# A change to a kernel

A Trainium2 kernel in Tile. Each change is traced through the code before it is run; then its result is given, and at the end why.

## The inputs

From the reference program:

~~~python
D_MODEL = 2048
BATCH = 1
SEQ = 256
DEPTH = 1
N_META = 16
HEAD_DIM = 128
FOX_HEADS = 8
SB_HEADS = 8
FOX_WIDTH = FOX_HEADS * HEAD_DIM
SB_WIDTH = SB_HEADS * HEAD_DIM
D_FF = 5632
Q_BLOCK = 128
RMS_EPS = 1e-6
FFN_RESIDUAL_WEIGHT = 0.5
FORGET_BIAS_INIT = 3.0
IN_SIZES = [FOX_WIDTH, FOX_WIDTH, FOX_WIDTH, FOX_HEADS,
            SB_WIDTH, SB_WIDTH, SB_WIDTH,
            D_MODEL, D_MODEL]
IN_PROJ_WIDTH = sum(IN_SIZES)
IN_SPLIT_POINTS = [int(v) for v in np.cumsum(IN_SIZES)[:-1]]
kernel_name = "hybrid_fox_stickbreak_macaron"
_drawn_inputs = setup_inputs
def setup_inputs(seed: int = 0) -> dict:
    key = jax.random.key(seed)
    ks = jax.random.split(key, 20)
    f32 = jnp.float32
    nrm = lambda k, shape, fan_in: jax.random.normal(k, shape, f32) * (fan_in ** -0.5)
    gain = lambda k, shape: 1.0 + 0.02 * jax.random.normal(k, shape, f32)
    return {
        "x": jax.random.normal(ks[0], (BATCH, SEQ, D_MODEL), f32),
        "meta_tokens": jax.random.normal(ks[1], (N_META, D_MODEL), f32),
        "ffn1_norm": gain(ks[2], (DEPTH, D_MODEL)),
        "ffn1_w_gate": nrm(ks[3], (DEPTH, D_MODEL, D_FF), D_MODEL),
        "ffn1_w_up": nrm(ks[4], (DEPTH, D_MODEL, D_FF), D_MODEL),
        "ffn1_w_down": nrm(ks[5], (DEPTH, D_FF, D_MODEL), D_FF),
        "mix_norm": gain(ks[6], (DEPTH, D_MODEL)),
        "w_in": nrm(ks[7], (DEPTH, D_MODEL, IN_PROJ_WIDTH), D_MODEL),
        "b_forget": FORGET_BIAS_INIT + 0.1 * jax.random.normal(ks[8], (DEPTH, FOX_HEADS), f32),
        "fox_q_norm": gain(ks[9], (DEPTH, FOX_HEADS, HEAD_DIM)),
        "fox_k_norm": gain(ks[10], (DEPTH, FOX_HEADS, HEAD_DIM)),
        "w_branch_fox": nrm(ks[11], (DEPTH, FOX_WIDTH, D_MODEL), FOX_WIDTH),
        "w_branch_sb": nrm(ks[12], (DEPTH, SB_WIDTH, D_MODEL), SB_WIDTH),
        "w_out": nrm(ks[13], (DEPTH, D_MODEL, D_MODEL), D_MODEL),
        "ffn2_norm": gain(ks[14], (DEPTH, D_MODEL)),
        "ffn2_w_gate": nrm(ks[15], (DEPTH, D_MODEL, D_FF), D_MODEL),
        "ffn2_w_up": nrm(ks[16], (DEPTH, D_MODEL, D_FF), D_MODEL),
        "ffn2_w_down": nrm(ks[17], (DEPTH, D_FF, D_MODEL), D_FF),
    }
def setup_inputs(seed=0):
    import zlib
    import numpy as np
    out = dict(_drawn_inputs(seed))
    spreads = {}
    factors = {'ffn1_norm': 6.221,
     'mix_norm': 5.869,
     'b_forget': 19.374,
     'fox_q_norm': 8.0,
     'fox_k_norm': 8.0,
     'ffn2_norm': 7.493}
    for name, (base, spread) in spreads.items():
        noise = np.random.default_rng([zlib.crc32(name.encode()), seed]).standard_normal(out[name].shape)
        drawn = base * np.exp(spread * noise) if base else spread * noise
        out[name] = __import__('jax').numpy.asarray(drawn.astype(out[name].dtype))
    for name, factor in factors.items():
        out[name] = (out[name] * factor).astype(out[name].dtype)
    return out
~~~

## The kernel

This version passes the check below. Parts that the changes do not touch are left out, as marked.

~~~python
from contextlib import ExitStack
import concourse.bass as bass
import concourse.tile as tile
from concourse import mybir
from concourse._compat import with_exitstack
from concourse.masks import make_identity
F32 = mybir.dt.float32
F32R = mybir.dt.float32r
AF = mybir.ActivationFunctionType
ALU = mybir.AluOpType
AX = mybir.AxisListType
PSUM = bass.MemoryType.PSUM
DRAM = bass.MemoryType.DRAM
P = 128
D = 2048
KT = D // P
DFF = 5632
FT = DFF // P
NR = 256
NM = 16
NT = NR + NM
HD = 128
EPS = 1e-6
NEG = -(2.0 ** 100)
SCALE = HD ** -0.5
LN_EXP = "natural_log_exp_and_others"
V_BUFS = 25
RAW_BUFS = 5
SPLIT_BUFS = 3
LOAD_AHEAD = 6
SECOND_AHEAD = 9
SUMS_PACE = 0.87
SUMS_FROM = 12
PRE_BUFS = 9
F_BUFS = 8
SPLIT_AHEAD = 2
class Block:
    def __init__(self, w, row0, kts, col0, cols, rhs, n, evac, by_token=False, before=None, stacked=0):
        self.stacked = stacked
        self.w, self.row0, self.kts, self.col0, self.cols = w, row0, kts, col0, cols
        self.rhs, self.n, self.evac, self.by_token, self.before = rhs, n, evac, by_token, before
@with_exitstack
def hybrid_layer(ctx: ExitStack, tc: tile.TileContext, x, meta_tokens, ffn1_norm, ffn1_w_gate, ffn1_w_up,
# ... lines 44 to 48 left out
    cp = ctx.enter_context(tc.tile_pool(name="const", bufs=1))
    phases = []
    def phase(title):
        if phases:
            phases.pop().release()
        if title:
            phases.append(tc.alloc_tile_pool(name=title, reuse_waits="tile"))
    vp = ctx.enter_context(tc.tile_pool(name="vals", bufs=V_BUFS))
    wp = ctx.enter_context(tc.tile_pool(name="weights", bufs=SPLIT_BUFS))
    tp = ctx.enter_context(tc.tile_pool(name="temps", bufs=1))
    psp = ctx.enter_context(tc.tile_pool(name="psum", bufs=8, space=PSUM))
    dp = ctx.enter_context(tc.tile_pool(name="scratch", bufs=1, space=DRAM))
    phase("sums")
    uid = [0]
    def name(tag):
        uid[0] += 1
        return f"{tag}_{uid[0]}"
    def slot(shape, dt):
        return vp.tile(shape, dt, tag="v", name=name("v"))
    def temp(shape, dt, tag, bufs=1):
        return tp.tile(shape, dt, tag=tag, name=name(tag), bufs=bufs)
    def ptile(shape, dt, tag, bufs=1):
        return phases[-1].tile(shape, dt, tag=tag, name=name(tag), bufs=bufs)
    def aux():
        return psp.tile([P, 512], F32, tag="ps", name=name("aux"))
    def const(shape, dt, tag):
        return cp.tile(shape, dt, tag=tag, name=tag)
    lanes = {k: [] for k in ("misc", "prep", "attend", "turn")}
    waits = dict.fromkeys(lanes, 0)
    def tick():
        for k, lane in lanes.items():
            if waits[k]:
                waits[k] -= 1
            while lane and not waits[k]:
                try:
                    waits[k] = next(lane[0]) or 1
                except StopIteration:
                    lane.pop(0)
    def drain(*which):
        while any(lanes[k] for k in which):
            tick()
# ... lines 90 to 99 left out
    def load_constants():
        for i, g in enumerate((ffn1_norm, mix_norm, ffn2_norm)):
            nc.gpsimd.dma_start(grow[16 * i:16 * i + 16, :], g.rearrange("o (k p) -> (o k) p", p=P))
        nc.gpsimd.dma_start(grow[48:56, :], fox_q_norm[0])
        nc.gpsimd.dma_start(grow[56:64, :], fox_k_norm[0])
        nc.gpsimd.dma_start(bfg[:], b_forget.rearrange("o h -> h o"))
    exps = []
    def tables():
        return tc.keep_in_program_order(act.preload_act_table_set(LN_EXP)).ins
# ... lines 109 to 111 left out
    def other_constants():
        yield 8
        g_ps = aux()
        pe.transpose(g_ps[:, :64], grow[:], ident[:64, :64])
        dve.tensor_copy(gcol[:], g_ps[:, :64])
        dve.tensor_scalar(gq[:], gcol[:, 48:56], SCALE, None, op0=ALU.mult)
        yield
    ac = {}
    def open_attention():
        phase("attention")
        for n in ("onesr", "urev", "urevm", "negone"):
            ac[n] = ptile([P, P], F32R, n)
        ac["smask"] = ptile([P, 2, NR], F32, "smask")
        ac["pw"] = ptile([P, 2, 384], F32, "pw")
        nc.gpsimd.memset(ac["pw"][:, :, NT:], 0.0)
        lanes["misc"].append(attention_constants())
    def attention_constants():
        tc.keep_in_program_order(dve.tensor_copy(ac["onesr"][:], ones[:]))
        tc.keep_in_program_order(dve.tensor_scalar(ac["negone"][:], ones[:], -1.0, None, op0=ALU.mult))
        nc.gpsimd.memset(ac["smask"][:], 0.0)
        strictly_before(ac["smask"], NEG)
# ... lines 133 to 149 left out
    def strictly_before(t, fill):
        for i in range(2):
            nc.gpsimd.affine_select(t[:, i, :], t[:, i, :], pattern=[[1, NR]], compare_op=ALU.is_gt,
                                    fill=fill, base=-128 * i, channel_multiplier=-1)
    def split(hi, lo, src):
        act.activation(hi, src, AF.Copy)
        dve.tensor_tensor(lo, src, hi.bitcast(F32), op=ALU.subtract)
    def rsqrt_newton(dst, y, half):
        dve.tensor_tensor(dst, y, y, op=ALU.mult)
        dve.tensor_tensor(dst, dst, half, op=ALU.mult)
        dve.scalar_tensor_tensor(dst, dst, 1.5, y, op0=ALU.add, op1=ALU.mult)
    def split_stacked(hi, lo, src, n, p0):
        act.activation(hi, src, AF.Copy)
        dve.tensor_tensor(lo[:, :n], src[:, :n], hi[:, :n].bitcast(F32), op=ALU.subtract)
        stack(hi[:, n:], src[:, n:], p0)
    def stack(hi, src, p0):
        ps = slice(p0, p0 + 32)
        dve.tensor_tensor(hi[ps], src[ps], hi[ps].bitcast(F32), op=ALU.subtract)
    def copies_of_meta(t, c):
        nc.gpsimd.memset(t[:, c + NM:c + P], 0.0)
        to = t[:, c + 32:c + 96].rearrange("p (a b) -> p a b", a=2)[:, :, :NM]
        nc.gpsimd.tensor_copy(to, t[:, c:c + NM].unsqueeze(1).to_broadcast([P, 2, NM]))
    def pair(t, k):
        return t[:, k % 2, 0, :], t[:, k % 2, 1, :]
    class Norm:
        def __init__(self, g0, n, wide=True):
            self.g0, self.n, self.wide = g0, n, wide
            self.parts = []
            self.acc = temp([P, NT], F32, "sqacc")
            self.done, self.then, self.lag = False, None, 11
            self.r = temp([P, NT], F32, "rbc", bufs=2) if wide else None
            self.rtok = temp([P, 2], F32, "rtok", bufs=2)
        def tile_of(self, kt):
            if kt % 2 == 0:
                self.parts.append(slot([P, 2, 2, self.n], F32R))
            return pair(self.parts[kt // 2], kt)
# ... lines 186 to 201 left out
        def finish(self):
            if self.wide:
                self.by_feature()
                yield 2
            self.by_token()
            self.done = True
            yield 1
            if self.then:
                yield from self.then()
        def by_token(self):
            ps = aux()
            for i in range(2):
                pe.matmul(ps[:, i:i + 1], self.acc[:, i * P:(i + 1) * P], ones[:, :1], start=True, stop=True)
            half = temp([P, 4], F32, "st", bufs=4)
            y = temp([P, 4], F32, "st", bufs=4)
            dve.tensor_scalar(half[:, :2], ps[:, :2], -0.5 / D, -0.5 * EPS, op0=ALU.mult, op1=ALU.add)
            with tc.issue_after(tables()):
                act.activation(y[:, :2], ps[:, :2], AF.Ln, scale=1.0 / D, bias=eps_c[:])
            act.activation(y[:, :2], y[:, :2], AF.Exp, scale=-0.5)
            rsqrt_newton(self.rtok[:], y[:, :2], half[:, :2])
        def by_feature(self):
            n, ps = self.n, aux()
            pe.matmul(ps[:, :n], ones[:], self.acc[:, :n], start=True, stop=True)
            y = temp([P, NT], F32, "sq", bufs=2)[:, :n]
            half = temp([P, NT], F32, "half")[:, :n]
            with tc.issue_after(tables()):
                act.activation(y, ps[:, :n], AF.Ln, scale=1.0 / D, bias=eps_c[:])
            act.activation(y, y, AF.Exp, scale=-0.5)
            dve.tensor_scalar(half, ps[:, :n], -0.5 / D, -0.5 * EPS, op0=ALU.mult, op1=ALU.add)
            rsqrt_newton(self.r[:, :n], y, half)
        def rhs(self, kt):
            return self.parts[kt // 2][:, kt % 2, :, :]
        def close_up(self, c):
            t = self.parts[c][:].rearrange("p k m t -> p (k m t)")[:, :4 * NR]
            t = t.rearrange("p (k m t) -> p k m t", k=2, m=2)
            act.activation(t, self.parts[c][:, :, :, :NR].bitcast(F32), AF.Copy)
            self.parts[c] = t
    res = [slot([P, 4, NT], F32) for _ in range(4)]
    def resid(kt):
        return res[kt // 4][:, kt % 4, :]
    kept = [dp.tile([P, 4 * NT], F32, tag=f"res{c}", name=f"res{c}") for c in range(4)]
    def put_by(c):
        nc.sync.dma_start(kept[c][:], res[c][:].rearrange("p j t -> p (j t)"))
        res[c] = None
    def fetch(c):
        res[c] = slot([P, 4, NT], F32)
        nc.sync.dma_start(res[c][:].rearrange("p j t -> p (j t)"), kept[c][:])
# ... lines 249 to 257 left out
    def load_x(c):
        t = slot([P, 2, 256], F32)
        q = nc.sync.dma_start(t[:], x[0][:, c * 256:(c + 1) * 256].rearrange("(t p) d -> p t d", p=P))
        xs.append(t)
        return q
    META = ((0, 2, 96, 0), (2, 8, 0, 0), (8, 16, 0, 1))
    def load_meta(i, engine):
        k0, k1, p0, h = META[i]
        return engine.dma_start(ms[p0:p0 + (k1 - k0) * NM, h, :],
                                meta_tokens[:, k0 * P:k1 * P].rearrange("t (k p) -> k t p", p=P))
    def warm_up(n):
        p = aux()
        for i in range(n):
            pe.matmul(p[:, :P], warm, warm, start=True, stop=True)
    def first_gains():
        g_ps = aux()
        pe.transpose(g_ps[:, :16], grow1[:], ident[:16, :16])
        dve.tensor_copy(gcol1[:], g_ps[:, :16])
    def first_meta(p, i):
        k0, k1, p0, h = META[i]
        rows = slice(p0, p0 + (k1 - k0) * NM)
        pe.transpose(p[:, k0 * NM:k1 * NM], ms[rows, h, :], ident[rows, rows])
        ks = slice(k0, k1)
        t = p[:, :2 * P].rearrange("p (k t) -> p k t", t=NM)[:, ks, :]
        g = gcol1[:][:, ks].unsqueeze(2).to_broadcast([P, k1 - k0, NM])
        dve.tensor_tensor(mgain[:, ks, :], t, g, op=ALU.mult)
    def first_transposes(c, between=None):
        ps = [aux(), aux()]
        for i in range(2):
            for j in range(2):
                pe.transpose(ps[i][:, j * P:(j + 1) * P], xs[c][:, j, i * P:(i + 1) * P], ident[:])
            if between and i == 0:
                between()
        return ps
    def first_parts(kt, p):
        hi, lo = norm1.tile_of(kt)
        g = gcol1[:, kt:kt + 1]
        act.activation(hi[:, :NR], p[:, :NR], AF.Copy, scale=g)
        if kt == 0:
            high_half(0)
            first_meta_parts(0)
        dve.scalar_tensor_tensor(lo[:, :NR], p[:, :NR], g, hi[:, :NR].bitcast(F32), op0=ALU.mult, op1=ALU.subtract)
    def first_meta_parts(c):
        t = norm1.parts[c]
        src = mgain[:, 2 * c:2 * c + 2, :]
        hi, lo = t[:, :, 0, NR:], t[:, :, 1, NR:]
        dve.tensor_copy(hi, src)
        dve.tensor_tensor(lo, src, hi.bitcast(F32), op=ALU.subtract)
    def first_residual(c, ps):
        for i in range(2):
            dve.tensor_copy(resid(2 * c + i)[:, :NR], ps[i][:, :NR])
    def first_norm(c, then=None):
        ps = first_transposes(c)
        if then:
            then()
        for i in range(2):
            first_parts(2 * c + i, ps[i])
        first_meta_parts(c)
        split_unit(c)
        first_residual(c, ps)
        for i in {1: (0, 1), 4: (4, 5), 5: (6,), 6: (7,), 7: ()}.get(c, (c,)):
            first_squares(i)
        if c == 2:
            meta_squares()
    def first_start():
        warm_up(4)
        first_gains()
        m = aux()
        ps = first_transposes(0, lambda: first_meta(m, 0))
        pe.transpose(m[:, 2 * P:3 * P], warm, ident[:])
        first_parts(0, ps[0])
        low_half(0)
        first_parts(1, ps[1])
        split_half(0, 1)
        first_products(0)
        first_meta(m, 1)
        first_residual(0, ps)
        first_products(1)
        first_norm(1)
        raws.pop(0)
        halves.pop(0)
        def rest():
            first_meta(m, 2)
            dve.tensor_copy(mraw, m[:, :2 * P].rearrange("p (k t) -> p k t", t=NM))
            for c in range(4):
                nc.gpsimd.tensor_copy(res[c][:, :, NR:], mraw[:, 4 * c:4 * c + 4, :])
        return rest
    def first_squares(c):
        for j in range(2):
            s = temp([P, 256], F32, "sq", bufs=2)
            act.activation(s[:], xs[c][:, j, :], AF.Square, accum_out=sums[:, j, c:c + 1])
    def meta_squares():
        dve.tensor_reduce(msel, ident[:].rearrange("p (k t) -> p t k", t=NM), axis=AX.X, op=ALU.add)
        for h in range(2):
            s = temp([P, 256], F32, "sq", bufs=2)
            act.activation(s[:, :P], ms[:, h, :], AF.Square, accum_out=msum[:, h:h + 1])
    def first_factors():
        a = temp([P, 4], F32, "st", bufs=4)
        y = temp([P, 4], F32, "st", bufs=4)
        half = temp([P, 4], F32, "st", bufs=4)
        pm = aux()
        for h in range(2):
            pe.matmul(pm[:NM, :1], msel, msum[:, h:h + 1], start=h == 0, stop=h == 1)
        dve.memset(a[:], 1.0)
        dve.tensor_reduce(a[:, 0:2], sums[:, 0:2, :], axis=AX.X, op=ALU.add)
        dve.tensor_copy(a[:NM, 2:3], pm[:NM, :1])
        act.activation(y[:], a[:], AF.Ln, scale=1.0 / D, bias=eps_c[:])
        act.activation(y[:], y[:], AF.Exp, scale=-0.5)
        dve.tensor_scalar(half[:], a[:], -0.5 / D, -0.5 * EPS, op0=ALU.mult, op1=ALU.add)
        rsqrt_newton(a[:], y[:], half[:])
        diag = temp([P, NT], F32, "half")
        for j in range(2):
            dve.tensor_scalar(diag[:, j * P:(j + 1) * P], ident[:], a[:, j:j + 1], None, op0=ALU.mult)
        dve.tensor_scalar(diag[:NM, NR:NT], ident[:NM, :NM], a[:NM, 2:3], None, op0=ALU.mult)
        yield 11
        p = aux()
        pe.matmul(p[:, :NR], ones[:], diag[:, :NR], start=True, stop=True)
        pe.matmul(p[:, NR:NT], ones[:NM, :], diag[:NM, NR:NT], start=True, stop=True)
        dve.tensor_copy(norm1.r[:], p[:, :NT])
        norm1.done = True
        yield 2
    blocks = []
    def turn(u, dest, t0):
        yield 6
        for j0 in range(0, 4, 2):
            p = aux()
            for j in range(2):
                for i in range(2):
                    c = (j0 + j) * P
                    pe.transpose(p[:, (2 * j + i) * P:(2 * j + i + 1) * P], u[:, i, c:c + P], ident[:])
            h = slot([P, 2, 2, NR], F32R)
            split(h[:, :, 0, :], h[:, :, 1, :], p[:].rearrange("p (j t) -> p j t", j=2))
            dest[(t0 + j0) // 2] = h
            yield 2
    def ffn(norm_of, n, wg, wu, wd, parts, down):
        hs = {}
        def gate_up(part, tiles):
            for b0 in range(0, len(tiles), 4):
                sil = {}
                def begin(b0=b0, sil=sil):
                    sil["t"] = slot([P, 4, n], F32)
                def ev_gate(j, ps, sil=sil):
                    s = sil["t"][:, j, :]
                    assert norm_of().done
                    dve.tensor_tensor(s, ps[:, :n], norm_of().r[:, :n], op=ALU.mult)
                    act.activation(s, s, AF.Silu)
                def ev_up(j, ps, b0=b0, sil=sil, part=part):
                    if j % 2 == 0:
                        hs[part, b0 + j] = slot([P, 2, 2, n], F32R)
                    hi, lo = pair(hs[part, b0 + j // 2 * 2], j)
                    s = sil["t"][:, j, :]
                    u = temp([P, NT], F32, "sq", bufs=2)[:, :n]
                    dve.tensor_tensor(u, ps[:, :n], norm_of().r[:, :n], op=ALU.mult)
                    dve.tensor_tensor(u, u, s, op=ALU.mult)
                    split(hi, lo, u)
                rhs = lambda kt: norm_of().rhs(kt)
                col = tiles[b0] * P
                gate_begin = begin
                def ev_gate0(j, ps, begin=gate_begin, ev=ev_gate):
                    if j == 0:
                        begin()
                    ev(j, ps)
# ... lines 420 to 422 left out
        for part, count in enumerate(parts):
            tiles = list(range(t0, t0 + count))
            gate_up(part, tiles)
            for c in range(4):
                def rhs(kt, part=part):
                    return hs[part, kt // 2 * 2][:, kt % 2, :, :]
                blocks.append(Block(wd, t0 * P, count, c * 512, 512, rhs, n,
                                    (lambda j, ps, part=part, c=c: down(part, c, j, ps))))
            t0 += count
    norms = {}
    PARTS = (24, 20)
    def down1(part, c, j, ps):
        kt = 4 * c + j
        r = resid(kt)
        dve.scalar_tensor_tensor(r, ps[:, :NT], 0.5, r, op0=ALU.mult, op1=ALU.add)
        if part == len(PARTS) - 1:
            if kt == 0:
                norms["mix"] = Norm(16, NT)
            norms["mix"].add(kt, r)
    ffn(lambda: norm1, NT, ffn1_w_gate[0], ffn1_w_up[0], ffn1_w_down[0], PARTS, down1)
    wi = w_in[0]
    mix = lambda: norms["mix"]
    mrhs = lambda kt: mix().rhs(kt)
    rreal = lambda: mix().r[:, :NR]
    negc_d = dp.tile([8, NT], F32, tag="negc", name="negc")
    cq = const([P, 2, 8], F32, "cq")
    def ev_forget(j, ps):
# ... lines 450 to 457 left out
        dve.tensor_tensor(z[:], z[:], mix().r[:8, :], op=ALU.mult)
        dve.tensor_scalar(z[:], z[:], bfg[:], None, op0=ALU.add)
        act.activation(a[:], z[:], AF.Abs)
        act.activation(a[:], a[:], AF.Exp, scale=-1.0)
# ... lines 462 to 464 left out
        for i in range(2):
            s = slice(i * P, (i + 1) * P)
            last = c[:, NT - 1:NT] if i == 0 else c[:, P - 1:P]
            dve.tensor_tensor_scan(c[:, s], ones[:8, :], z[:, s], last, op0=ALU.mult, op1=ALU.add)
        dve.tensor_scalar(a[:], c[:], -1.0, None, op0=ALU.mult)
        nc.gpsimd.dma_start(negc_d[:], a[:])
        lanes["misc"].append(columns(c))
    def columns(c):
        yield 20
        pc = aux()
        for i in range(2):
            pe.transpose(pc[:, i * 8:(i + 1) * 8], c[:, i * P:(i + 1) * P], ident[:8, :8])
        dve.tensor_copy(cq[:].rearrange("p a h -> p (a h)"), pc[:, :16])
    heads = {}
    def fox_evac(which, h0):
        def ev(j, ps):
            if which == "q":
                heads["f", h0 + j] = slot([P, 912], F32)
            t = heads["f", h0 + j]
            if which == "q":
                dve.tensor_tensor(t[:, NT:NT + NR], ps[:, :NR], rreal(), op=ALU.mult)
            elif which == "k":
                dve.tensor_tensor(t[:, :NT], ps[:, :NT], mix().r[:], op=ALU.mult)
            else:
                dve.tensor_tensor(t[:, 528:528 + NT], ps[:, :NT], mix().r[:], op=ALU.mult)
                copies_of_meta(t, 784)
                start_head(fox_prep, fox_attend, h0 + j, t)
# ... lines 492 to 508 left out
    def o_of(kind, h):
        if (kind, h // 2) not in o_slots:
            o_slots[kind, h // 2] = slot([P, 2, 2, NR], F32R)
        return pair(o_slots[kind, h // 2], h)
    def values(v):
        pv = aux()
        for i in range(3):
            pe.transpose(pv[:, i * P:(i + 1) * P], v[:, i * P:(i + 1) * P], ident[:])
        vh = ptile([P, 384], F32R, "vh", bufs=2)
        vl = ptile([P, 384], F32R, "vl", bufs=2)
        split_stacked(vh[:], vl[:], pv[:, :384], 2 * P, 64)
        return vh, vl
    def times_values(kind, h, vh, vl, wh, wl):
        po = aux()
        n = 0
        for i in range(3):
            ks = slice(i * P, (i + 1) * P)
            for a, b in ((vh, wh), (vh, wl), (vl, wh))[:1 if i == 2 else 3]:
                pe.matmul(po[:, :NR], a[:, ks], b[:, i * NR:(i + 1) * NR], start=n == 0, stop=n == 6)
                n += 1
        return po
    def start_head(prep, attend, h, t):
        parts = {}
        lanes["prep"].append(prep(h, t, parts))
        lanes["attend"].append(attend(h, t, parts))
    ready = []
    def room():
        return len(ready) < 2
    def hold(parts):
        while "kq" not in parts or "v" not in parts:
            yield 1
# ... lines 540 to 588 left out
    def fox_attend(h, t, parts):
# ... lines 590 to 593 left out
        for i in range(2):
# ... lines 595 to 605 left out
            dve.reciprocal(st[:, 2:3], st[:, 1:2])
            dve.tensor_scalar(pw[:, i, :NT], pw[:, i, :NT], st[:, 2:3], None, op0=ALU.mult)
            to = pw[:, i, NR + 32:NR + 96].rearrange("p (a b) -> p a b", a=2)[:, :, :NM]
            dve.tensor_copy(to, pw[:, i, NR:NT].unsqueeze(1).to_broadcast([P, 2, NM]))
        yield 7
        pa, pb = aux(), aux()
        wh = ptile([P, 3 * NR], F32R, "R3", bufs=2)
# ... lines 613 to 626 left out
    def sb_prep(h, t, parts):
        while not room():
            yield 1
        ready.append(h)
        hi = ptile([P, 640], F32R, "kqh", bufs=2)
        lo = ptile([P, 640], F32R, "kql", bufs=2)
        split(hi[:], lo[:], t[:, :640])
        yield 4
        parts["v"] = values(t[:, 640:1024])
        yield 4
        parts["kq"] = hi, lo
# ... lines 638 to 642 left out
        def mm(o, a, b, start=False, stop=False):
            pe.matmul(o, a, b, start=start, stop=stop, skip_group_check=True)
# ... lines 645 to 689 left out
        wh = ptile([P, 3 * NR], F32R, "R3", bufs=2)
# ... lines 691 to 699 left out
    def gate_evac(kind, c):
        def ev(i, ps):
            if i == 0:
                gates[kind, c] = slot([P, 2, 512], F32)
            g, r = gates[kind, c][:, i, :], mix().rtok[:, i:i + 1]
            if kind == "f":
                act.activation(g, ps[:], AF.Sigmoid, scale=r)
            else:
                dve.tensor_scalar(g, ps[:], r, None, op0=ALU.mult)
        return ev
    merged = {}
    def out_evac(c):
        def ev(j, ps):
            kt = 4 * c + j
            r = resid(kt)
            dve.tensor_tensor(r[:, :NR], r[:, :NR], ps[:, :NR], op=ALU.add)
            if kt == 0:
                norms["ffn2"] = Norm(32, NR)
                norms["ffn2"].then, norms["ffn2"].lag = normal_forms, 4
            norms["ffn2"].add(kt, r)
        return ev
    def branch_forms(kind, forms, pace):
        full = []
        for k in range(2):
            full.append(fslot([P, 4, NR], F32))
            for j in range(2):
# ... lines 726 to 728 left out
                yield pace
        x = lambda i, k: full[k][:, :, i * P:(i + 1) * P]
        t = fslot([P, 2, 4, P], F32)
        def form(n, d, a, b, op):
            dve.tensor_tensor(d, a, b, op=op)
            yield pace
            f = forms[n] = fslot([P, 2, 4, P], F32R)
            split(f[:, 0], f[:, 1], d)
            yield pace
# ... lines 738 to 744 left out
        def sigmoids():
            for c in range(4):
                g = gates["s", c]
                with tc.issue_after(exps[-1].ins):
                    act.activation(g[:], g[:], AF.Sigmoid)
                yield 5
# ... lines 751 to 755 left out
    def merged_rhs(kt):
        return merged[kt // 2][:, kt % 2, :, :]
# ... lines 758 to 775 left out
    SEVENS = tuple(range(1, 11))
    PART = (1, 2, 2, 2, 2, 1, 1)
    EARLY = 35
    FEW = (9, 12, 15, 18)
    SOME = FEW + (21, 23, 25)
    MORE = (5, 7) + SOME
    DENSE = (1, 4, 7, 9, 10, 12, 13, 15, 16, 18, 21, 23, 25)
    BETWEEN = {1: FEW, 2: FEW, 3: SOME, 4: MORE, 5: SOME, 6: MORE, 7: SOME, 8: MORE, 9: MORE, 10: DENSE}
    acc = {}
    forms = {}
    def residual_by_token():
        for c in range(4):
            acc[c] = slot([P, 2, 512], F32)
            for i in range(2):
                ps = aux()
                for j in range(4):
                    pe.transpose(ps[:, j * P:(j + 1) * P], resid(4 * c + j)[:, i * P:(i + 1) * P], ident[:])
                act.activation(acc[c][:, i, :], ps[:], AF.Copy)
                yield 1
    def normal_forms():
# ... lines 796 to 806 left out
        def x(i, k, c):
            return res[2 * k + c][:, :, i * P:(i + 1) * P]
        def pool():
            return fslot if len(forms) < 4 else slot
        def plain(n, i, k):
            f = pool()
            hi, lo = forms[n] = f([P, 8, P], F32R), f([P, 8, P], F32R)
            for c in range(2):
                split(hi[:, 4 * c:4 * c + 4, :], lo[:, 4 * c:4 * c + 4, :], x(i, k, c))
                yield 2
        def summed(n, t, a, b, op):
            f = pool()
            hi, lo = forms[n] = f([P, 8, P], F32R), f([P, 8, P], F32R)
            for c in range(2):
                cs = slice(4 * c, 4 * c + 4)
                dve.tensor_tensor(t[:, cs, :], a(c), b(c), op=op)
                yield 1
                split(hi[:, cs, :], lo[:, cs, :], t[:, cs, :])
                yield 2
        yield from plain("a11", 0, 0)
        t = slot([P, 8, P], F32)
        tq = lambda c: t[:, 4 * c:4 * c + 4, :]
        yield from summed("s1", t, lambda c: x(1, 0, c), lambda c: x(1, 1, c), ALU.add)
        yield from summed("s2", t, tq, lambda c: x(0, 0, c), ALU.subtract)
        yield from plain("a12", 0, 1)
        yield from plain("a22", 1, 1)
        yield from summed("s4", t, lambda c: x(0, 1, c), tq, ALU.subtract)
        t3 = slot([P, 8, P], F32)
        yield from summed("s3", t3, lambda c: x(0, 0, c), lambda c: x(1, 0, c), ALU.subtract)
    def fslot(shape, dt):
        return ptile(shape, dt, "f", F_BUFS)
    def down2(last, c, i, ps):
        a = acc[c][:, i, :]
        w = 256 if last and c == 3 else 512
        for k in range(0, 512, w):
            ks = slice(k, k + w)
            dve.scalar_tensor_tensor(a[:, ks], ps[:, ks], 0.5, a[:, ks], op0=ALU.mult, op1=ALU.add)
            if last:
                q = nc.sync if k else nc.scalar
                q.dma_start(out[i * P:(i + 1) * P, c * 512 + k:c * 512 + k + w], a[:, ks])
    hs2 = {}
    def plain_group(g):
        u = {}
        factor = lambda i: norms["ffn2"].rtok[:, i:i + 1]
        def ev_gate(i, ps):
            if i == 0:
                u["t"] = slot([P, 2, 512], F32)
            assert norms["ffn2"].done
            act.activation(u["t"][:, i, :], ps[:], AF.Silu, scale=factor(i))
        def ev_up(i, ps):
            s = u["t"][:, i, :]
            dve.scalar_tensor_tensor(s, ps[:], factor(i), s, op0=ALU.mult, op1=ALU.mult)
            if i == 1:
                lanes["turn"].append(turn(u["t"], hs2, 4 * g))
        def rhs(kt):
            return norms["ffn2"].rhs(kt)
        return [Block(w[0], 0, KT, g * 512, 512, rhs, NR, ev, True)
                for w, ev in ((ffn2_w_gate, ev_gate), (ffn2_w_up, ev_up))]
    def down_blocks(t0, count, last):
        return [Block(ffn2_w_down[0], t0 * P, count, c * 512, 512,
                      lambda kt: hs2[(t0 + kt) // 2][:, kt % 2, :, :], NR,
                      lambda i, ps, c=c: down2(last, c, i, ps), True) for c in range(4)]
    class Branch:
        ORDER = [(p, u) for p in ("p1", "p2", "p6", "p7", "p4", "p5", "p3") for u in range(2)]
        PLACE = {"p1": (0, 0), "p2": (0, 1), "p4": (1, 1)}
        FORM = {"p5": "s1", "p6": "s2", "p7": "s3", "p3": "s4"}
        BANK = {"p1": "a", "p6": "a", "p7": "a", "p4": "a", "p5": "c", "p3": "c", "p2": "b"}
        SUM = {"p5": 0, "p7": 1, "p6": 2, "p4": 3}
        W = {"p1": (0, 0), "p2": (0, 1), "p3": (1, 1)}
        def __init__(self, kind, w, c, forms):
            self.kind, self.w, self.c, self.forms = kind, w, c, forms
            self.g, self.banks, self.sums = f"{kind}{c}", {}, {}
        def weights(self, n, k, u):
            r, c = (4 * k + 2 * u) * P, (self.c + n) * 512
            return self.w[0][r:r + 2 * P, c:c + 512].rearrange("(k p) c -> p k c", p=P)
        def made(self, p):
            return False
        def source(self, p, u):
            if p in self.SUM:
                return self.sums[self.SUM[p], u][:].rearrange("p (k c) -> p k c", k=2)
            return self.weights(*self.W[p], u)
        def form(self, p, j, m):
            if p in self.FORM:
                return self.forms[self.FORM[p]][:, m, j, :]
            i, k = self.PLACE[p]
            h = 4 * k + j
            return o_slots[self.kind, h // 2][:, h % 2, m, i * P:(i + 1) * P]
        def products(self, p, u, wh, wl):
            k = self.BANK[p]
            if k not in self.banks:
                self.banks[k] = psp.tile([P, 512], F32, tag="ps", name=name("acc"))
                if p == "p1" and self.c == 0 and self.kind == "f":
                    lanes["misc"].append(branch_forms("f", self.forms, 1))
            ps = self.banks[k]
            fresh = p in ("p1", "p2", "p5")
            for n, (m, b, i) in enumerate([(m, wh, i) for i in range(2) for m in range(2)]
                                          + [(0, wl, i) for i in range(2)]):
                pe.matmul(ps[:], self.form(p, 2 * u + i, m), b[:, i, :], start=fresh and u == 0 and n == 0,
                          stop=u == 1 and n == 5, skip_group_check=True)
            if u == 1:
                getattr(self, p)(ps)
        def gate(self, n, i, by):
            c = self.c + n
            g = gates[self.kind, c]
            dve.tensor_tensor(g[:, i, :], g[:, i, :], by, op=ALU.mult)
            if self.kind == "f":
                dve.tensor_tensor(g[:, i, :], g[:, i, :], gates["s", c][:, i, :], op=ALU.add)
                if i != n:
                    lanes["turn"].append(turn(g, merged, 4 * c))
        def p1(self, ps):
            self.y = fslot([P, 2, 512], F32)
            act.activation(self.y[:, 0, :], ps[:], AF.Copy)
        def p2(self, ps):
            t = self.y[:, 0, :]
            dve.tensor_tensor(t, t, ps[:], op=ALU.add)
            self.gate(0, 0, t)
        def p6(self, ps):
            act.activation(self.y[:, 0, :], ps[:], AF.Copy)
        def p7(self, ps):
            act.activation(self.y[:, 1, :], ps[:], AF.Copy)
        def p4(self, ps):
            self.gate(0, 1, ps[:])
        def p5(self, ps):
            t = self.y[:, 1, :]
            dve.tensor_tensor(t, t, ps[:], op=ALU.add)
            self.gate(1, 1, t)
        def p3(self, ps):
            t = self.y[:, 0, :]
            dve.tensor_tensor(t, t, ps[:], op=ALU.add)
            self.gate(1, 0, t)
    class Group:
        ORDER = ([("p1", u) for u in range(4)] + [("p5", u) for u in range(4)]
                 + [(p, u) for u in range(4) for p in ("p6", "p2", "p4")]
                 + [("p3", u) for u in range(4)] + [("p7", u) for u in range(4)])
        FORM = {"p1": "a11", "p2": "a12", "p3": "s4", "p4": "a22", "p5": "s1", "p6": "s2", "p7": "s3"}
        BANK = {"p1": "a", "p6": "a", "p7": "a", "p5": "c", "p3": "c", "p2": "b", "p4": "d"}
        SUM = {"p5": 0, "p7": 1, "p6": 2}
        W = {"p1": (0, 0), "p2": (0, 1), "p3": (1, 1)}
        def __init__(self, g):
            self.g, self.banks, self.t, self.sums = g, {}, {}, {}
        def source(self, p, u):
            if p in self.SUM:
                return self.sums[self.SUM[p], u][:].rearrange("p (k c) -> p k c", k=2)
            return self.weights(*self.W[p], u)
        def weights(self, n, k, u):
            return weights_of((ffn2_w_gate, ffn2_w_up)[n][0], k, u, self.g)
        def made(self, p):
            return p == "p4"
        def products(self, p, u, wh, wl):
            k = self.BANK[p]
            if k not in self.banks:
                self.banks[k] = psp.tile([P, 512], F32, tag="ps", name=name("acc"))
# ... lines 959 to 961 left out
            for n, (a, b, i) in enumerate([(a, wh, i) for i in range(2) for a in (xh, xl)]
                                          + [(xh, wl, i) for i in range(2)]):
                pe.matmul(ps[:], a[:, 2 * u + i, :], b[:, i, :], start=fresh and u == 0 and n == 0,
                          stop=u == 3 and n == 5, skip_group_check=True)
            if u == 3:
                getattr(self, p)(ps)
        def p1(self, ps):
            self.gate, self.up = slot([P, 2, 512], F32), slot([P, 2, 512], F32)
            act.activation(self.gate[:, 0, :], ps[:], AF.Copy)
        def p5(self, ps):
            act.activation(self.up[:, 1, :], ps[:], AF.Copy)
        def p6(self, ps):
            act.activation(self.up[:, 0, :], ps[:], AF.Copy)
        def p2(self, ps):
            t = self.gate[:, 0, :]
            dve.tensor_tensor(t, t, ps[:], op=ALU.add)
            act.activation(t, t, AF.Silu)
        def p4(self, ps):
            act.activation(self.gate[:, 1, :], ps[:], AF.Copy)
        def p3(self, ps):
            t = self.up[:, 0, :]
            dve.tensor_tensor(t, t, ps[:], op=ALU.add)
            dve.tensor_tensor(t, t, self.gate[:, 0, :], op=ALU.mult)
        def p7(self, ps):
            t, s = self.up[:, 1, :], self.gate[:, 1, :]
            dve.tensor_tensor(s, ps[:], s, op=ALU.subtract)
            act.activation(s, s, AF.Silu)
            dve.tensor_tensor(t, t, ps[:], op=ALU.add)
            dve.tensor_tensor(t, t, s, op=ALU.mult)
            lanes["turn"].append(turn(self.up, hs2, 4 * self.g))
    def weights_of(w, half, u, g):
        r = (8 * half + 2 * u) * P
        return w[r:r + 2 * P, g * 512:(g + 1) * 512].rearrange("(k p) c -> p k c", p=P)
# ... lines 995 to 997 left out
    SOURCES = (0, 0), (1, 0), (1, 1)
    def store(group, u, ts, i):
        d = dp.tile([P, 1024], F32, tag=f"sum{group.g}_{i}_{u}", name=f"sum{group.g}_{i}_{u}")
        nc.sync.dma_start(d[:], ts[i][:].rearrange("p k c -> p (k c)"))
        group.sums[i, u] = d
    def add(ts, i):
        t1, t3, t2 = ts[:3]
        if i == 3:
            dve.tensor_tensor(ts[3][:], ts[3][:], t2[:], op=ALU.subtract)
        elif i == 0:
            dve.tensor_tensor(t1[:], t3[:], t1[:], op=ALU.subtract)
        elif i == 1:
            dve.tensor_tensor(t3[:], t2[:], t3[:], op=ALU.subtract)
        else:
            dve.tensor_tensor(t2[:], t2[:], t1[:], op=ALU.subtract)
    work = ([(b, u) for b in branches[2:] for u in range(2)]
            + [(group, u) for group in groups.values() for u in range(4)])
    def weight_sums():
        last = None
        for group, u in work[:EARLY] + [(None, 0)]:
            ts = []
            for i, w in enumerate(SOURCES):
                if group:
# ... lines 1021 to 1023 left out
                    ts.append(t)
                if last and i:
                    add(last[2], i)
                yield
            for i in range(3):
                if last:
                    store(*last, i)
                if group and i == 2:
                    add(ts, 0)
                yield
            last = (group, u, ts) if group else None
    def late_sums():
        for b, u in work[:4]:
# ... lines 1037 to 1059 left out
    def units_of(bs):
        return [(b, k0, 1024 // b.cols) for b in bs for k0 in range(0, b.kts, 1024 // b.cols)]
    fill = [(b, p, u) for b in branches for p, u in Branch.ORDER]
    units, spread, placed, half = [], 0, 0, KT
    for b in blocks:
        for k, unit in enumerate(units_of([b])):
            units.append(unit)
            if b in beside or b is blocks[gated] and k < 3:
                spread += 1
                due = 28 * max(0, spread - 2) // (half - 2) if spread < half else 28 + 28 * (spread - half) // (half + 3)
                units += fill[placed:due]
                placed = due
    second = len(units)
    mixer = next(u for u, (b, _, _) in enumerate(units) if getattr(b, "w", None) is wi)
    last_values = max(u for u, (b, k, _) in enumerate(units) if b is blocks[gated - 9] and k == 0)
    outs = next(u for u, (b, _, _) in enumerate(units) if getattr(b, "rhs", None) is merged_rhs)
    first = next(u for u, (b, _, _) in enumerate(units) if isinstance(b, Branch))
    LATE_PACE = ((mixer + 26, 1), (mixer + 42, 0), (mixer + 74, 0.5), (first, 0.85), (first + 10, 0),
                 (outs - 14, 0.4), (outs + 11, 0), (second, 1))
    units += units_of(plain_group(0))
    seven = [(groups[g], p, u) for g in sorted(groups) for p, u in Group.ORDER]
    starts = [4 * sum(PART[:i]) for i in range(len(PART))]
    down = [down_blocks(t0, 4 * n, t0 + 4 * n == FT) for t0, n in zip(starts, PART)]
    eight = [u for bs in down for u in units_of(bs)]
    for k, (g, p, u) in enumerate(seven):
        units.append((g, p, u))
        if k % 28 in BETWEEN[g.g]:
            units.append(eight.pop(0))
    units += eight
    raws, halves, banks, newest = {}, {}, {}, []
    def raw_tile(shape):
        if opened and loaded % 8 >= RAW_BUFS:
            return ptile(shape, F32, "raw", 8 - RAW_BUFS)
        return wp.tile(shape, F32, tag="raw", name=name("raw"), bufs=RAW_BUFS)
    def load(u):
        b, k0, n = units[u]
        if isinstance(b, (Branch, Group)):
            if not b.made(k0):
                t = raw_tile([P, 2, 512])
                nc.sync.dma_start(t[:], b.source(k0, n))
                raws[u] = t
            return
        t = raw_tile([P, n, b.cols])
        rows = slice(b.row0 + k0 * P, b.row0 + (k0 + n) * P)
        q = nc.sync.dma_start(t[:], b.w[rows, b.col0:b.col0 + b.cols].rearrange("(k p) c -> p k c", p=P))
        newest[:] = [q.ins]
        raws[u] = t
    def split_unit(u):
        b, k0, n = units[u]
        if isinstance(b, (Branch, Group)):
            wh, wl = (wp.tile([P, 2, 512], F32R, tag=t, name=name(t)) for t in ("wh", "wl"))
            raw = b.t.pop(k0) if b.made(k0) else raws.pop(u)
            act.activation(wh[:], raw[:], AF.Copy)
            if k0 == "p6" and b.made("p4"):
                b.t["p4"] = raw
            elif k0 == "p2" and b.made("p4"):
                t = b.t["p4"]
                dve.tensor_tensor(t[:], t[:], raw[:], op=ALU.subtract)
            dve.tensor_tensor(wl[:], raw[:], wh[:].bitcast(F32), op=ALU.subtract)
            halves[u] = (wh, wl)
            return
        if b.stacked:
            raw, s = raws.pop(u), b.stacked
            g = gcol[:, 16 + k0:16 + k0 + n].unsqueeze(2).to_broadcast([P, n, s])
            dve.tensor_tensor(raw[:, :, :s], raw[:, :, :s], g, op=ALU.mult)
            halves[u] = (raw, None)
            return
        wh = wp.tile([P, n, b.cols], F32R, tag="wh", name=name("wh"))
        wl = wp.tile([P, n, b.cols], F32R, tag="wl", name=name("wl"))
        split(wh[:], wl[:], raws.pop(u)[:])
        halves[u] = (wh, wl)
    def split_half(u, i):
        wh, wl = halves[u]
        split(wh[:, i, :], wl[:, i, :], raws[u][:, i, :])
    def high_half(u):
        b, k0, n = units[u]
        wh, wl = halves[u] = tuple(wp.tile([P, n, b.cols], F32R, tag=t, name=name(t)) for t in ("wh", "wl"))
        dve.tensor_copy(wh[:, 0, :], raws[u][:, 0, :])
    def low_half(u):
        wh, wl = halves[u]
        dve.tensor_tensor(wl[:, 0, :], raws[u][:, 0, :], wh[:, 0, :].bitcast(F32), op=ALU.subtract)
    def first_products(i):
        b, wh, wl = blocks[0], *halves[0]
        if i == 0:
            banks[b] = [psp.tile([P, 512], F32, tag="ps", name=name("acc")) for _ in range(4)]
        x = b.rhs(i)
        for w, m in ((wh, 0), (wh, 1), (wl, 0)):
            for j in range(4):
                pe.matmul(banks[b][j][:, :NT], w[:, i, j * P:(j + 1) * P], x[:, m, :NT],
                          start=i == 0 and w is wh and m == 0, stop=False)
    def high_first(b, k0, n, wh, wl):
        ps = banks[b]
        for w, ticks in ((wh, (1, 2)), (wl, (0, 3))):
            for j in range(4):
                for i in range(n):
                    x = b.rhs(k0 + i)
                    for m in range(2 if w is wh else 1):
                        pe.matmul(ps[j][:, :b.n], w[:, i, j * P:(j + 1) * P], x[:, m, :b.n],
                                  start=w is wh and k0 + i + m == 0, stop=False)
                while midway:
                    midway.pop()()
                if j in ticks:
                    tick()
    def products(u):
        b, k0, n = units[u]
        wh, wl = halves.pop(u)
        if isinstance(b, (Branch, Group)):
            b.products(k0, n, wh, wl)
            tick()
            return
        outs = 2 if b.by_token else b.cols // P
        if k0 == 0:
            if b.before:
                b.before()
            banks[b] = [psp.tile([P, 512], F32, tag="ps", name=name("acc")) for _ in range(outs)]
        wide = not b.by_token and b.n == NR
        if b.by_token:
            def token(i, j):
                x = b.rhs(k0 + i)
                cs = slice(j * P, (j + 1) * P)
                return x[:, 0, cs], x[:, 1, cs]
            if u == len(units) - 1:
                for j in range(2):
                    for w in (wh, wl):
                        for i in range(n):
                            for a in token(i, j)[:2 if w is wh else 1]:
                                pe.matmul(banks[b][j][:], a, w[:, i, :], start=False, stop=w is wl and i == n - 1)
                    b.evac(j, banks[b][j])
                return
            for w in (wh, wl):
                for j in range(2):
                    for i in range(n):
                        for m, a in enumerate(token(i, j)[:2 if w is wh else 1]):
                            pe.matmul(banks[b][j][:], a, w[:, i, :], start=w is wh and k0 + i + m == 0,
                                      stop=w is wl and k0 + i == b.kts - 1)
                    if w is wl and k0 + n == b.kts:
                        b.evac(j, banks[b][j])
                    tick()
        if not b.by_token and not b.stacked and b.n > NR and k0 + n < b.kts:
            high_first(b, k0, n, wh, wl)
            return
        for j in range(0 if b.by_token else outs):
            ps = banks[b][j]
            cs = slice(j * P, (j + 1) * P)
            if wide:
                xs_of = [b.rhs(k0 + i) for i in range(n)]
                for i, x in enumerate(xs_of):
                    pe.matmul(ps[:].rearrange("p (a t) -> p a t", a=2), wh[:, i, cs], x[:, :, :NR],
                              start=k0 + i == 0, stop=False, skip_group_check=True)
                for i, x in enumerate(xs_of):
                    pe.matmul(ps[:, :NR], wl[:, i, cs], x[:, 0, :NR], start=False, stop=k0 + i == b.kts - 1,
                              skip_group_check=True)
            for i in range(n if b.stacked else 0):
                k = k0 + i
                q = 32 * (k % 4)
                pe.matmul(ps[q:q + b.stacked, :b.n], wh[:, i, :b.stacked], resid(k), start=k < 4,
                          stop=k >= b.kts - 4, skip_group_check=True)
            for i in range(0 if wide or b.stacked else n):
                x = b.rhs(k0 + i)
                first, last = k0 + i == 0, k0 + i == b.kts - 1
                o, xh, xl = ps[:, :b.n], x[:, 0, :b.n], x[:, 1, :b.n]
                terms = ((o, wh[:, i, cs], xh), (o, wh[:, i, cs], xl), (o, wl[:, i, cs], xh))
                for m, (o, a, c) in enumerate(terms):
                    pe.matmul(o, a, c, start=first and m == 0, stop=last and m == len(terms) - 1)
            if wide and k0 + n == b.kts:
                t = temp([P, NR], F32, "sum", bufs=3)
                act.activation(t[:], ps[:, NR:2 * NR], AF.Copy)
                dve.tensor_tensor(t[:], t[:], ps[:, :NR], op=ALU.add)
                ps = t
            if k0 + n == b.kts:
                if b is blocks[0]:
                    held.append((b.evac, j, ps))
                else:
# ... lines 1233 to 1237 left out
    held, midway = [], []
    sums_due = 0.0
    def first_block():
        while held:
            evac, j, ps = held.pop(0)
            evac(j, ps)
            yield 1
    def ahead(u):
        nonlocal loaded, done, sums_due, late_due, late_pool
        if SUMS_FROM <= u < mixer - 2:
            sums_due += SUMS_PACE
            while sums_due >= 1:
                sums_due -= 1
                next(ahead_sums, None)
        if 4 <= u - last_values < 4 + KT // 2:
            mix().close_up(u - last_values - 4)
        if u == first - 7:
            open_branches()
        if mixer + 11 <= u < mixer + 15:
            put_by(u - mixer - 11)
        if outs + 4 <= u < outs + 12 and (u - outs) % 2 == 0:
            fetch((u - outs - 4) // 2)
        if u == outs + 4:
# ... lines 1261 to 1271 left out
    def load_first():
        b, k0, n = units[0]
        t = wp.tile([P, n, b.cols], F32, tag="raw", name=name("raw"), bufs=RAW_BUFS)
        for k in range(n):
            q = nc.sync.dma_start(t[:, k, :], b.w[k * P:(k + 1) * P, :b.cols])
        raws[0] = t
        return q
# ... lines 1279 to 1289 left out
    with tc.manual_schedule(engines={act.engine, dve.engine, pe.engine}):
        act.preload_act_table_set(LN_EXP)
        meta = first_start()
        for u in range(1, KT // 2 - 1):
            midway.append(lambda: first_norm(u + 1, meta if u == 1 else None))
            if u == KT // 2 - 3:
                lanes["misc"] += [first_factors(), first_block(), other_constants()]
# ... lines 1297 to 1302 left out
    assert not any(lanes.values())
    assert next(ahead_sums, None) is None and next(ahead_late, None) is None and not any(g.t for g in groups.values())
    phase(None)
_INS = ['x', 'meta_tokens', 'ffn1_norm', 'ffn1_w_gate', 'ffn1_w_up', 'ffn1_w_down', 'mix_norm', 'w_in',
        'b_forget', 'fox_q_norm', 'fox_k_norm', 'w_branch_fox', 'w_branch_sb', 'w_out', 'ffn2_norm',
        'ffn2_w_gate', 'ffn2_w_up', 'ffn2_w_down']
_OUTS = [((1, 256, 2048), 'float32')]
def kernel(**inputs):
# ... lines 1311 to 1317 left out
    for name in _INS:
        a = _np.ascontiguousarray(inputs[name])
        arrays[f"in_{name}_dram"] = a
        args.append(nc.dram_tensor(f"in_{name}_dram", a.shape, _mybir.dt.from_np(a.dtype), kind="ExternalInput").ap())
    for i, (shape, dtype) in enumerate(_OUTS):
        dt = _mybir.dt.from_np(_np.dtype(dtype))
        args.append(nc.dram_tensor(f"out_{i}_dram", shape, dt, kind="ExternalOutput").ap())
# ... lines 1325 to 1330 left out
~~~

## The check

Each version is built for the chip and then run in the instruction-level simulator with its race detector on. The run must end, and the outputs must be finite and agree with the reference within bounds. A version can fail by a data race, a semaphore race, a deadlock, NaN or inf, wrong values, a read of memory that it has not written, or a refusal by the build. The simulator fills memory that was never written with NaN and refuses most reads of bytes that still belong to an earlier tile. Tile gives a tile its slot at its first write; tiles of one tag take their slots in the order in which the code first writes them, while other ready work may be reordered; a deadlock over slots is found when the kernel is built. The race detector takes semaphore waits and drains, with what follows from them, as order. Queue order serves between TensorE's matmuls and transposes, except in the row-tile case below; on another engine it does not order a compute instruction's write after an earlier compute instruction's read, whatever the distance. It also counts as data races, when nothing orders them, two engines on one PSUM bank and 32-partition quadrant, reads included; two matmuls from different row tiles of one tiling mode into one bank and quadrant; and two Pool instructions in which different Q7 cores both read or both write the same 16 partitions, the cores being counted from each operand's start partition. A wait on an engine's compute instruction covers its earlier compute instructions. Most reads of SBUF or PSUM bytes last written under another tensor's name are refused, padding included.

## Change 1, to the kernel above

~~~diff
--- before.py
+++ after.py
@@ -330,10 +330,7 @@
         first_parts(1, ps[1])
         split_half(0, 1)
         first_products(0)
-        first_meta(m, 1)
-        first_residual(0, ps)
-        first_products(1)
-        first_norm(1)
+        first_products(1, lambda: first_norm(1, lambda: (first_meta(m, 1), first_residual(0, ps))))
         raws.pop(0)
         halves.pop(0)
         def rest():
@@ -1138,7 +1135,7 @@
     def low_half(u):
         wh, wl = halves[u]
         dve.tensor_tensor(wl[:, 0, :], raws[u][:, 0, :], wh[:, 0, :].bitcast(F32), op=ALU.subtract)
-    def first_products(i):
+    def first_products(i, between=None):
         b, wh, wl = blocks[0], *halves[0]
         if i == 0:
             banks[b] = [psp.tile([P, 512], F32, tag="ps", name=name("acc")) for _ in range(4)]
@@ -1147,6 +1144,8 @@
             for j in range(4):
                 pe.matmul(banks[b][j][:, :NT], w[:, i, j * P:(j + 1) * P], x[:, m, :NT],
                           start=i == 0 and w is wh and m == 0, stop=False)
+            if between and w is wh and m == 0:
+                between()
     def high_first(b, k0, n, wh, wl):
         ps = banks[b]
         for w, ticks in ((wh, (1, 2)), (wl, (0, 3))):
~~~

### Trace

1. Hunks in order.
 - Hunk 1 (`first_start`): drops the straight sequence `first_meta(m, 1)`, `first_residual(0, ps)`, `first_products(1)`, `first_norm(1)`. It becomes `first_products(1, lambda: first_norm(1, lambda: (first_meta(m, 1), first_residual(0, ps))))`. Touched: PSUM tag "ps" tiles, `mgain`, `res[0]`, `norm1.parts[1]`, tags "wh"/"wl", `sums`.
 - Hunk 2: signature `first_products(i, between=None)`.
 - Hunk 3: calls `between()` inside the term loop when `w is wh and m == 0`.

2. Hunk 3, the loop by hand. The terms are `(wh, 0), (wh, 1), (wl, 0)`. The condition holds only on the first term, so `between()` runs once, after four matmuls. The call for i = 0 passes None. `wh` and `wl` were unpacked from `halves[0]` beforehand, and `halves.pop(0)` still comes after. No naming fault arises here.

3. Hunk 1, order of emission after the change.
 - PE: four matmuls of kt 1, term (wh, 0).
 - `first_norm(1, then)` begins with `ps = first_transposes(c)`, giving two `aux()` tiles and four transposes of `xs[1]`.
 - Then `then()`: `first_meta(m, 1)` emits `pe.transpose(p[:, k0 * NM:k1 * NM], ...)` and the DVE multiply into `mgain`. `first_residual(0, ps)` emits two DVE `tensor_copy` reads of the old `ps`.
 - Then `first_parts(2, ...)`, `first_parts(3, ...)`, `first_meta_parts(1)`, `split_unit(1)`, residual 1, squares 0 and 1, and the remaining eight matmuls.

4. Is `mgain` ready for `first_meta_parts(1)`? It reads `mgain[:, 2:4, :]`. `META[1]` is (2, 8, 0, 0), writing k tiles 2 to 7, and `first_meta(m, 1)` is traced before it. That is written before it is read.

5. Do PSUM slots suffice? The pool is `bufs=8`, one tag "ps". First writes in order: warm-up `p` (1), `g_ps` (2), `ps[0]` (3), `m` (4, through `between` after i == 0), `ps[1]` (5), `banks[b]` (6, 7, 8, 9), then the new transposes' pair (10, 11).
 - Tile 9 takes the slot of `p` or `g_ps`, both finished: `p` has no reader, and `g_ps` is last read by the copy to `gcol1`.
 - Still in use after tile 9: `ps[0]`, `ps[1]`, `m`, four banks, making 7. One slot remains.
 - `m` cannot go: `first_meta(m, 2)` in `rest()` still uses it. The banks accumulate until block 0 ends. The old pair waits for `first_residual(0, ps)`, which reads `ps[0]` and `ps[1]`.

6. So tile 10 takes the last slot, and tile 11, first written by the transposes into `ps[1]` of chunk 1, has none. It needs a release of an old `ps` tile, that is, the DVE copy `dve.tensor_copy(resid(2 * c + i)[:, :NR], ps[i][:, :NR])` for c = 0. Before the change that copy was emitted ahead of `first_transposes(1)`: 5 live plus 2 new came to 7.

7. Is a late release merely a stall? Queue order decides. `first_start` runs under `tc.manual_schedule(engines={act.engine, dve.engine, pe.engine})`, so PE and DVE follow the code's order.
 - PE: the transpose into tile 11 precedes `first_meta(m, 1)`'s transpose.
 - DVE: `first_meta(m, 1)`'s multiply into `mgain` precedes the residual copies and reads what that PE transpose writes in `m`.
 - Cycle: tile 11's transpose waits for the residual copy; the copy is behind the `mgain` multiply; the multiply waits for the transpose of `ms`; that transpose is behind tile 11's on PE. The Trainium skill says MATMULs start and complete in program order and VectorE's queue is strict FIFO, so hardware would offer no way out either.
 - Even without the `mgain` link, the copy that frees the slot is emitted later than the write needing it.

8. Could another pair be freed sooner? `first_parts(0, ps[0])` and `first_parts(1, ps[1])` are already emitted, but they are not the last readers; the residual copies are. No escape.

9. Remaining places. `split_unit(1)` takes the second of three "wh"/"wl" slots, `halves[0]` holding one; that closes. The accumulation flags of `banks[b]` are unchanged: `start` only for i == 0. The interleaved transposes go to other tiles, hence other banks, so they clear none of the accumulating bits. `raws[1]` is popped by `split_unit(1)`, as earlier. `first_squares(0)` reads only `xs[0]`.

10. Weighing. The one fault is the ninth simultaneous PSUM tile, reached on every schedule that keeps the code's order on PE and DVE. It is met while the kernel is built, before any value exists. Forecast: a slot deadlock reported at build. What leaves some doubt is only how `manual_schedule` orders those engines, which is not printed.

Verdict before the run: it deadlocks (chance of passing: 5 in 100).

### Result

The version deadlocked.

~~~text
DeadlockException: Deadlock detected!
Tile raw_22_144 (needed by I-145, InstDMACopy from kernel.py::1101) is waiting for a slot of tag 'raw' of pool 'weights' (bufs=5); all of that tag's slots are held by raw_12_124, raw_14_128, raw_16_132, raw_18_136, raw_20_140.
Tile aux_38_205 (needed by I-208, InstMatmult from kernel.py::288) is waiting for a slot of tag 'ps' of pool 'psum' (bufs=8); all of that tag's slots are held by acc_33_184, acc_34_185, acc_35_186, acc_36_187, aux_27_161, aux_28_162, aux_29_163, aux_37_204.
If the tiles on a line above must be live at the same time, raise bufs= for their tag or give some of them another tag.
[cut]
~~~

## Trying a fix

Steps 6 and 7 found it: `aux_38_205` is their tile 11. The eight holders are the banks `acc_33_184` to `acc_36_187`, `m` (`aux_27_161`), the old pair (`aux_28_162`, `aux_29_163`) and tile 10 (`aux_37_204`). The residual copies must precede the new transposes.

~~~diff
--- before.py
+++ after.py
@@ -331,5 +331,6 @@
         split_half(0, 1)
         first_products(0)
-        first_products(1, lambda: first_norm(1, lambda: (first_meta(m, 1), first_residual(0, ps))))
+        first_residual(0, ps)
+        first_products(1, lambda: first_norm(1, lambda: first_meta(m, 1)))
         raws.pop(0)
         halves.pop(0)
~~~

The residual copies now stand on VectorE behind work whose inputs are already produced, so the old pair frees its slots without PE passing tile 11: four banks, `m` and two new tiles make seven. `mgain` is still written before `first_meta_parts(1)`, and `wh`/`wl` need two of three slots. The `raw_22_144` wait has no reader moved by the change, so it likely clears too; that line and the left-out code leave some doubt. Chance of passing: 88 in 100.

The patched version passed the check.

The eight holders in the message bear out the slot count, and the run bears out the move; the patched version was not run on a chip. The patch cures the fault and gives up only the copies' late place. "Must precede the new transposes" is too strong: swapping the two calls inside the lambda would also break the printed loop, untried. "No reader moved by the change" is wrong: `split_unit(1)`, which reads `raws[1]`, moved ahead of eight matmuls.

## Why change 1 failed

Tile's rule decides: a tile gets its slot at its first write, and the tag's `bufs=8` is in the code. Before the change, `first_residual(0, ps)` stood ahead of `first_norm(1)`, so the old pair's last reads waited for nothing behind the new transposes. Why all five 'raw' tiles were still held the printed code does not settle; that wait went away with the same patch.

On a chip. The build stops while the instructions are being ordered, so no program exists and nothing reaches a chip.

The trace in hindsight. Steps 5 to 7 decided it, and their count and loop hold. Step 7's remark "Even without the `mgain` link" gives emission order and by itself closes no loop; no run tested that. Step 10's doubt about `manual_schedule` is settled only so far as the build reported the deadlock and the patched version passed. The trace did not foresee the 'raw' line of the message.

To carry over. When a change moves the first write of a tile ahead of the last read of an older tile of the same tag under a fixed engine order, count the live tiles of the tag at the new first write. If none of the tag's slots is free there, check whether every read that could release one waits, directly or through other work, for the blocked write or for an instruction queued behind it.
